# A change to a kernel

A Trainium2 kernel in Tile. Each change is traced through the code before it is run; then its result is given, and at the end why.

## The inputs

From the reference program:

~~~python
D_MODEL = 1024
BATCH = 1
SEQ = 2048
DEPTH = 1
D_MIX = D_MODEL
HEAD_DIM = 64
A_WIDTH = D_MIX // 4
A_BLOCKS = A_WIDTH // HEAD_DIM
A_BLOCK = HEAD_DIM
CONV_W = 4
LRU_C = 8.0
B_WIDTH = 3 * D_MIX // 8
B_HEADS = B_WIDTH // HEAD_DIM
B_DK = HEAD_DIM
B_DV = HEAD_DIM
B_FDIM = B_HEADS * B_DK
CHUNK = 64
C_WIDTH = D_MIX - A_WIDTH - B_WIDTH
C_HEADS = C_WIDTH // HEAD_DIM
C_HEAD = HEAD_DIM
C_LORA_W = 64
C_LORA_A = 64
C_LORA_G = 128
C_COLS = 3 * C_WIDTH + C_LORA_W + C_LORA_A + C_LORA_G
P_SIZES = (A_WIDTH, A_WIDTH, B_FDIM, B_FDIM, B_WIDTH, B_WIDTH, C_COLS)
P_WIDTH = 2 * A_WIDTH + 2 * B_FDIM + 2 * B_WIDTH + C_COLS
D_FF = -(-8 * D_MODEL // (3 * 256)) * 256
NORM_EPS = 1e-6
GN_EPS = 64e-5
kernel_name = 'hybrid_rglru_hgrn2_rwkv7_block'
_first_inputs = setup_inputs
_narrow_inputs = setup_inputs
~~~

The reference program's inputs, by name, type and shape:

~~~text
x: float32 [1, 2048, 1024]
c: float32 [1, 1024]
norm1_g: float32 [1, 1024]
norm2_g: float32 [1, 1024]
ada_w: float32 [1, 1024, 6144]
ada_b: float32 [1, 6144]
w_in: float32 [1, 1024, 3456]
conv_w: float32 [1, 4, 256]
conv_b: float32 [1, 256]
rg_w: float32 [1, 4, 64, 64]
rg_b: float32 [1, 256]
ig_w: float32 [1, 4, 64, 64]
ig_b: float32 [1, 256]
lru_lam: float32 [1, 256]
hgrn_lb: float32 [1, 384]
rwkv_mu: float32 [1, 1408]
rwkv_w0: float32 [1, 384]
rwkv_w_up: float32 [1, 64, 384]
rwkv_a0: float32 [1, 384]
rwkv_a_up: float32 [1, 64, 384]
rwkv_g_up: float32 [1, 128, 384]
rwkv_k_k: float32 [1, 384]
rwkv_k_a: float32 [1, 384]
rwkv_r_k: float32 [1, 6, 64]
rwkv_lnx_w: float32 [1, 384]
rwkv_lnx_b: float32 [1, 384]
mix_beta: float32 [1, 1024]
w_out: float32 [1, 1024, 1024]
ffn_w_gate: float32 [1, 1024, 2816]
ffn_w_up: float32 [1, 1024, 2816]
ffn_w_down: float32 [1, 2816, 1024]
final_g: float32 [1024]
~~~

## The kernel

This version passes the check below.

~~~python
from contextlib import contextmanager
from itertools import chain, islice, zip_longest
import numpy as np
import concourse.bass as bass
import concourse.tile as tile
from concourse import mybir
from concourse._compat import with_exitstack
F = mybir.dt.float32
R = mybir.dt.float32r
I8 = mybir.dt.int8
AF = mybir.ActivationFunctionType
OP = mybir.AluOpType
PSUM = bass.MemoryType.PSUM
T = 2048
D = 1024
FF = 2816
TB = 512
KC = D // 128
NB = T // TB
NF = FF // 128
NIN = 27
NCH = TB // 64
NG = TB // 128
EPS = 1e-6
GN_EPS = 64e-5
DEC = 0.6065306597126334
PCOLS = {}
IN_ORDER = (25, 26, 19, 16, 22, 7, 4, 10, 13, 0, 2, 20, 17, 23, 8, 5, 11, 14, 1, 3, 21, 18, 24, 9, 6, 12, 15)
def _param_cols():
    n = 0
    for name, k in (("c", 8), ("n1", 8), ("n2", 8), ("ada_b", 48), ("conv_w", 8), ("conv_b", 2), ("rg_b", 2),
                    ("ig_b", 2), ("lam", 2), ("lb", 3), ("mu", 11), ("w0", 3), ("a0", 3), ("k_k", 3), ("k_a", 3),
                    ("r_k", 3), ("lnx_w", 3), ("lnx_b", 3), ("beta", 8), ("final_g", 8)):
        PCOLS[name] = (n, n + k)
        n += k
    return n
NPAR = _param_cols()
@with_exitstack
def hybrid_kernel(ctx, tc, x, par, ada_w, w_in, rgw, igw, w_up, a_up, g_up, w_out,
                  w_gate, w_upf, w_down, cst, msk, out):
    nc = tc.nc
    V, A, G, PE, SP = nc.vector, nc.scalar, nc.gpsimd, nc.tensor, nc.sync
    cp = ctx.enter_context(tc.tile_pool(name="cp", bufs=1))
    dp = ctx.enter_context(tc.tile_pool(name="dp", bufs=1))
    mp = ctx.enter_context(tc.tile_pool(name="mp", bufs=1))
    pp = ctx.enter_context(tc.tile_pool(name="pp", bufs=1, space=PSUM))
    clock = {"feed": 0, "mix": 1000000, "dense": 2000000}
    @contextmanager
    def level(name):
        outer = tc.cur_priority
        tc.cur_priority = clock[name]
        yield
        clock[name] = tc.cur_priority
        tc.cur_priority = outer
    def act(o, i, f=AF.Copy, **k):
        return A.activation(o, i, f, **k)
    def stt(o, a, s, b, op0, op1):
        return V.scalar_tensor_tensor(o, a, s, b, op0=op0, op1=op1)
    def ts(o, a, s1, s2, op0, op1):
        return V.tensor_scalar(o, a, s1, s2, op0=op0, op1=op1)
    NBUF = {"tr": 10, "th": 8}
    def tile_of(tag, dt=F):
        return mp.tile([128, 520], dt, name=tag, bufs=NBUF[tag])
    def tr_():
        return tile_of("tr")[:, 0:TB]
    def tr65_():
        return tile_of("tr").rearrange("p (c t) -> p c t", t=65)
    def th_():
        return tile_of("th")[:, 0:TB]
    def bank(tag, bufs):
        return pp.tile([128, 512], F, name=tag, bufs=bufs)
    def pm_():
        return bank("pm", 2)
    def ph_():
        return bank("ph", 2)
    def xs_():
        return dp.tile([128, TB], F, name="xs", bufs=11)
    def parts_():
        return dp.tile([128, TB], R, name="hh", bufs=16), dp.tile([128, TB], R, name="hl", bufs=16)
    P = cp.tile([128, NPAR], F, name="P")
    SP.dma_start(P, par)
    def pc(name, i=0):
        a, b = PCOLS[name]
        assert a + i < b
        return P[:, a + i:a + i + 1]
    def pcs(name):
        a, b = PCOLS[name]
        return P[:, a:b]
    C = mp.tile([128, 384 + 520], F, name="C")
    SP.dma_start(C, cst[:, 128:])
    ident = C[:, 0:128]
    cen = C[:, 128:256]
    gmask = C[:, 256:384]
    d0 = C[:, 384:904]
    M = mp.tile([128, 6, TB // 2], I8, name="M")
    def raw_w(src):
        w = dp.tile([128, TB], F, name="wr", bufs=3)
        SP.dma_start(w[:, :src.shape[1]], src)
        return w
    for l in range(0, 6, 2):
        V.tensor_copy(M[:, l:l + 2, :].rearrange("p l t -> p (l t)"), raw_w(msk[:, l * TB // 2:l * TB // 2 + TB]))
    cs = cp.tile([128, 8], F, name="cs")
    act(cs, pcs("c"), AF.Sigmoid)
    V.tensor_mul(cs, cs, pcs("c"))
    ab = PCOLS["ada_b"][0]
    Q = cp.tile([128, 80], F, name="Q")
    A1, B1 = Q[:, 64:72], Q[:, 72:80]
    aones = cp.tile([128, 128], R, name="aones")
    V.memset(aones.bitcast(F), 1.0)
    bones = cp.tile([128, 128], R, name="bones")
    V.tensor_copy(bones, raw_w(cst[:, 0:128])[:, 0:128])
    ones = cp.tile([128, 128], F, name="ones")
    V.memset(ones, 1.0)
    epsc = cp.tile([128, 3], F, name="epsc")
    V.memset(epsc[:, 0:1], EPS)
    V.memset(epsc[:, 1:2], GN_EPS)
    V.memset(epsc[:, 2:3], 1e-12)
    eps_n, eps_g, eps_k = epsc[:, 0:1], epsc[:, 1:2], epsc[:, 2:3]
    Q2 = cp.tile([128, 32], F, name="Q2")
    omu, nkk, oka, lb, olb = Q[:, 0:11], Q[:, 11:14], Q[:, 14:17], Q[:, 17:20], Q[:, 20:23]
    sp, nsp8, sp8 = Q[:, 24:26], Q[:, 26:28], Q[:, 28:30]
    s1, s2, s3 = Q[:, 32:35], Q[:, 35:38], Q[:, 38:41]
    A2, B2, G1, G2 = Q2[:, 0:8], Q2[:, 8:16], Q2[:, 16:24], Q2[:, 24:32]
    ts(omu, pcs("mu"), -1.0, 1.0, OP.mult, OP.add)
    ts(nkk, pcs("k_k"), -1.0, None, OP.mult, OP.bypass)
    ts(oka, pcs("k_a"), -1.0, 1.0, OP.mult, OP.add)
    V.tensor_sub(s1, pcs("lb"), pcs("lb"))
    act(s1, s1, AF.Exp)
    V.reciprocal(s2, s1)
    V.tensor_mul(s1, s1, s2)
    V.tensor_sub(lb, s1, s1)
    ts(olb, lb, -1.0, 1.0, OP.mult, OP.add)
    act(s1[:, 0:2], pcs("lam"), AF.Abs)
    act(s1[:, 0:2], s1[:, 0:2], AF.Exp, scale=-1.0)
    ts(s2[:, 0:2], s1[:, 0:2], 1.0, None, OP.add, OP.bypass)
    act(s3[:, 0:2], s2[:, 0:2], AF.Ln)
    ts(s2[:, 0:2], s2[:, 0:2], -1.0, None, OP.add, OP.bypass)
    ts(sp, s2[:, 0:2], 0.0, None, OP.is_equal, OP.bypass)
    V.tensor_add(s2[:, 0:2], s2[:, 0:2], sp)
    V.tensor_add(s3[:, 0:2], s3[:, 0:2], sp)
    V.reciprocal(s2[:, 0:2], s2[:, 0:2])
    V.tensor_mul(s3[:, 0:2], s3[:, 0:2], s2[:, 0:2])
    V.tensor_mul(s3[:, 0:2], s3[:, 0:2], s1[:, 0:2])
    ts(s2[:, 0:2], pcs("lam"), -1.0, 0.0, OP.mult, OP.max)
    V.tensor_add(sp, s2[:, 0:2], s3[:, 0:2])
    ts(nsp8, sp, -8.0, None, OP.mult, OP.bypass)
    ts(sp8, sp, 8.0, None, OP.mult, OP.bypass)
    wau = mp.tile([128, 384], F, name="wau")
    SP.dma_start(wau[0:64], w_up)
    SP.dma_start(wau[64:128], a_up)
    gup = mp.tile([128, 384], F, name="gup")
    SP.dma_start(gup, g_up)
    rgt = mp.tile([128, 2, 128], F, name="rgt")
    igt = mp.tile([128, 2, 128], F, name="igt")
    for j in range(2):
        SP.dma_start(rgt[:, j, :], rgw[j])
        SP.dma_start(igt[:, j, :], igw[j])
    ADA = {0: B1, 1: A1, 2: G1, 3: B2, 4: A2, 5: G2}
    def ada_tile(w, part, half, k):
        c = part * D + half * 512
        SP.dma_start(w, ada_w[k * 128:(k + 1) * 128, c:c + 512])
    def ada_scale(part):
        if part in (1, 4):
            dst = ADA[part]
            stt(dst, dst, 1.0, pcs("n1" if part == 1 else "n2"), OP.add, OP.mult)
    def ada_pe(part, half, tile):
        h = slice(half * 4, half * 4 + 4)
        dst, o = ADA[part], ab + part * 8
        p = ph_()
        for k in range(KC):
            w = tile()
            ada_tile(w, part, half, k)
            for j in range(4):
                PE.matmul(p[:, j:j + 1], w[:, j * 128:(j + 1) * 128], cs[:, k:k + 1], start=(k == 0 and j == 0),
                          stop=False, skip_group_check=True)
            yield
        V.tensor_add(dst[:, h], p[:, 0:4], P[:, o:o + 8][:, h])
    def ada_dve(part, half, tile):
        h = slice(half * 4, half * 4 + 4)
        dst, o = ADA[part], ab + part * 8
        with level("feed"):
            acc = xs_()
        for k in range(KC):
            with level("feed"):
                w = tile()
                ada_tile(w, part, half, k)
                if k:
                    stt(acc, w, cs[:, k:k + 1], acc, OP.mult, OP.add)
                else:
                    ts(acc, w, cs[:, k:k + 1], None, OP.mult, OP.bypass)
            yield
        with level("feed"):
            p = bank("pd", 2)
            for j in range(4):
                PE.matmul(p[:, j:j + 1], acc[:, j * 128:(j + 1) * 128], ones[:, 0:1], start=(j == 0), stop=False,
                          skip_group_check=True)
            V.tensor_add(dst[:, h], p[:, 0:4], P[:, o:o + 8][:, h])
    def ada_rest():
        for part in range(2, 6):
            for half in range(2):
                yield from ada_dve(part, half, lambda: dp.tile([128, TB], F, name="wr", bufs=3))
            with level("feed"):
                ada_scale(part)
    def split(src, hi, lo):
        act(hi, src)
        G.tensor_sub(lo, src, hi.bitcast(F))
    def split_v(src, hi, lo):
        act(hi, src)
        V.tensor_sub(lo, src, hi.bitcast(F))
    def w_parts():
        return dp.tile([128, TB], R, name="wh", bufs=4), dp.tile([128, TB], R, name="wl", bufs=4)
    def load_w(src, fn):
        ws = []
        with level("feed"):
            for c in range(0, src.shape[1], TB):
                n = min(TB, src.shape[1] - c)
                w = raw_w(src[:, c:c + n])
                hi, lo = w_parts()
                fn(w[:, :n], hi[:, :n], lo[:, :n])
                ws.append((hi, lo))
        return ws
    def project(h, ws):
        p = bank("pd", 2)
        n, tot = 0, 3 * len(h)
        with level("dense"):
            for k, (hh, hl) in enumerate(h):
                wh, wl = ws[k // 4]
                c = slice((k % 4) * 128, (k % 4 + 1) * 128)
                for a, b in ((wh, hh), (wh, hl), (wl, hh)):
                    PE.matmul(p, a[:, c], b, start=(n == 0), stop=(n == tot - 1))
                    n += 1
        return p
    def blocksum(src, p, tag):
        hi = tile_of(tag, R)[:, 0:TB]
        lo = tile_of(tag, R)[:, 0:TB]
        split_v(src, hi, lo)
        PE.matmul(p, bones, hi, start=True, stop=False)
        return p, PE.matmul(p, bones, lo, start=False, stop=True)
    def order(i, j):
        tc.add_manual_dep(i.ins, j.ins.name,
                          mybir.DependencyInfo(mybir.DependencyClass.NoSync, mybir.DependencyReason.DATA),
                          reason="order")
    def rsqrt_of(r, p, scale, eps):
        p, mm = p
        table = A.preload_act_table_set("natural_log_exp_and_others")
        order(table, mm)
        order(act(r, p, AF.Ln, scale=scale, bias=eps), table)
        act(r, r, AF.Exp, scale=-0.5)
        return r
    def square_sum(s, t):
        q = xs_()
        act(q, t, AF.Square)
        if s is None:
            return q
        V.tensor_add(s, s, q)
        return s
    def rstd_of(s):
        hi, lo = w_parts()
        split_v(s, hi, lo)
        p = bank("pd", 2)
        PE.matmul(p, aones, hi, start=True, stop=False)
        mm = PE.matmul(p, aones, lo, start=False, stop=True)
        r = dp.tile([128, TB], F, name="rstd", bufs=2)
        return rsqrt_of(r, (p, mm), 1.0 / D, eps_n)
    def load_x(src, b, k):
        t = xs_()
        SP.dma_start(t, src[k, :, b * TB:(b + 1) * TB])
        return t
    def x_stats(bs, step):
        for b in bs:
            s = None
            for k in range(KC):
                with level("feed"):
                    s = square_sum(s, load_x(x, b, k))
                if k % step == step - 1:
                    yield
            with level("feed"):
                RS[b] = rstd_of(s)
    def make_h(xt, rs, gain, shift):
        hs = []
        def low(k, t, hi, lo):
            stt(lo, t, shift[:, k:k + 1], hi.bitcast(F), OP.add, OP.subtract)
            hs.append((hi, lo))
        todo = []
        for k in range(KC):
            t = xs_()
            stt(t, xt(k), gain[:, k:k + 1], rs, OP.mult, OP.mult)
            hi, lo = parts_()
            act(hi, t, AF.Identity, bias=shift[:, k:k + 1])
            todo.append((k, t, hi, lo))
            if k > 1:
                low(*todo.pop(0))
        for a in todo:
            low(*a)
        return hs
    pcar = cp.tile([128, 11], F, name="pcar")
    V.memset(pcar, 0.0)
    Hc = cp.tile([128, 3, 64], F, name="Hc")
    V.memset(Hc, 0.0)
    pd = tc.dram_tile([NIN, 128, T], F, name="pd")
    yd = tc.dram_tile([KC, 128, T], F, name="yd")
    def load_p(t, c, b):
        SP.dma_start(t, pd[c, :, b * TB:(b + 1) * TB])
        return t
    def shifted(b, i, t):
        p = tile_of("tr")
        V.tensor_copy(p[:, 7:8], pcar[:, i:i + 1])
        load_p(p[:, 8:520], 16 + i, b)
        V.tensor_copy(pcar[:, i:i + 1], p[:, 519:520])
        act(t, p[:, 8:520], AF.Copy, scale=omu[:, i:i + 1])
        stt(t, p[:, 7:519], pc("mu", i), t, OP.mult, OP.add)
        return t
    def lora(b):
        t1 = mp.tile([128, TB], F, name="l1", bufs=1)
        shifted(b, 9, t1)
        act(t1[0:64], t1[0:64], AF.Tanh)
        t2 = mp.tile([128, TB], F, name="l2", bufs=1)
        shifted(b, 10, t2)
        act(t2, t2, AF.Sigmoid)
        return t1, t2
    HD = ((slice(0, 64), slice(64, 128)), (slice(64, 128), slice(0, 64)))
    def after(i, j):
        tc.add_manual_dep(i.ins, j.ins.name,
                          mybir.DependencyInfo(mybir.DependencyClass.NoSync, mybir.DependencyReason.DATA),
                          reason="a whole-array product between two row tiles")
    def c64(t):
        return t.rearrange("p (c t) -> p c t", t=64)
    def rwkv(b, pr, lr):
        cols = slice(pr * 128, (pr + 1) * 128)
        l1, l2 = lr
        k = shifted(b, 3 + pr, tr_())
        pz = pm_()
        PE.matmul(pz, wau[0:64, cols], l1[0:64], start=True, stop=True)
        sc = tr65_()
        V.memset(sc[:, :, 0:1], 0.0)
        act(sc[:, :, 1:65], c64(pz), AF.Sigmoid, bias=pc("w0", pr))
        pz = pm_()
        PE.matmul(pz, wau[64:128, cols], l1[64:128], start=True, stop=True)
        a = tr_()
        act(a, pz, AF.Sigmoid, bias=pc("a0", pr))
        cum = tr65_()
        V.tensor_tensor_scan(cum.rearrange("p c t -> p (c t)"), d0, sc.rearrange("p c t -> p (c t)"), 0.0,
                             op0=OP.mult, op1=OP.add)
        E = tr65_()
        act(E, cum, AF.Exp, scale=-DEC)
        Ei = tr_()
        act(c64(Ei), cum[:, :, 1:65], AF.Exp, scale=DEC)
        sq = tr_()
        act(sq, k, AF.Square, scale=pc("k_k", pr))
        rn = rsqrt_of(sq, blocksum(sq, pm_(), "tr"), 1.0, eps_k)
        kap = tr_()
        stt(kap, k, nkk[:, pr:pr + 1], rn, OP.mult, OP.mult)
        KG = mp.tile([128, 2, NCH, 128], F, name="KG", bufs=1)
        BK = mp.tile([128, NCH, 128], F, name="BK", bufs=1)
        GB = mp.tile([128, NCH, 128], F, name="GB", bufs=1)
        VS = mp.tile([128, 2, NCH, 64], F, name="VS", bufs=1)
        for e in range(2):
            s, o = HD[e]
            V.tensor_mul(KG[s, e, :, 0:64], c64(kap)[s], E[s, :, 0:64])
        stt(kap, kap, -1.0, a, OP.mult, OP.mult)
        for e in range(2):
            s, o = HD[e]
            V.tensor_mul(BK[s, :, e * 64:e * 64 + 64], c64(kap)[s], c64(Ei)[s])
        ts(a, a, pc("k_a", pr), oka[:, pr:pr + 1], OP.mult, OP.add)
        V.tensor_mul(k, k, a)
        for e in range(2):
            s, o = HD[e]
            V.tensor_mul(BK[s, :, 64 - e * 64:128 - e * 64], c64(k)[s], c64(Ei)[s])
        r = shifted(b, pr, tr_())
        for e in range(2):
            s, o = HD[e]
            V.tensor_mul(KG[s, e, :, 64:128], c64(r)[s], E[s, :, 1:65])
        we = mp.tile([128, NCH], F, name="we", bufs=2)
        V.tensor_copy(we, E[:, :, 64])
        stt(r, r, pc("r_k", pr), k, OP.mult, OP.mult)
        v = shifted(b, 6 + pr, tr_())
        pb, _ = blocksum(r, pm_(), "tr")
        p = pm_()
        for g in range(NG):
            PE.matmul(p[:, g * 128:(g + 1) * 128], v[:, g * 128:(g + 1) * 128], cen, start=True, stop=True)
        p4 = p.rearrange("p (g v) -> p g v", v=128)
        for e in range(2):
            s, o = HD[e]
            for par in range(2):
                src = p4[par * 64:par * 64 + 64, :, e * 64:e * 64 + 64]
                if e:
                    V.tensor_copy(VS[o, e, par:NCH:2, :], src)
                else:
                    act(VS[o, e, par:NCH:2, :], src)
        bonus = v
        V.tensor_mul(bonus, v, pb)
        for q in range(0, NCH, 4):
            for e in range(2):
                s, o = HD[e]
                p = pm_()
                for c in range(q, q + 4):
                    PE.matmul(p[:, (c - q) * 128:(c - q + 1) * 128], BK[s, c, :], KG[s, e, c, :], start=True, stop=True)
                pv = p.rearrange("p (c t) -> p c t", t=128)
                V.tensor_mul(GB[s, q:q + 4, :], pv[s], gmask[s, None, :].to_broadcast([64, 4, 128]))
                V.tensor_mul(KG[o, e, q:q + 4, :], pv[o], gmask[o, None, :].to_broadcast([64, 4, 128]))
        for q in range(0, NCH, 4):
            p = pm_()
            for c in range(q, q + 4):
                PE.transpose(p[:, (c - q) * 128:(c - q + 1) * 128], BK[:, c, :], ident)
            act(BK[:, q:q + 4, :], p.rearrange("p (c t) -> p c t", t=128))
        nd = tc.dram_tile([128, NCH, 64], F, name=f"nd{b}_{pr}")
        SP.dma_start(nd, GB[:, :, 0:64])
        NL = mp.tile([32, 32, 32], F, name="NL", bufs=1)
        for blk in range(4):
            b2 = blk % 2
            SP.dma_start(NL[blk * NCH:(blk + 1) * NCH],
                         nd[32 * blk:32 * blk + 32, :, 32 * b2:32 * b2 + 32].rearrange("j c i -> c j i"))
        V.memset(NL.rearrange("p a b -> p (a b)")[:, 0:1024:33], 1.0)
        for j in range(1, 31):
            n = 31 - j
            tmp = mp.tile([32, 240], F, name="ftmp", bufs=1)
            tv = tmp[:, :n * j].rearrange("p (c i) -> p c i", i=n)
            V.tensor_mul(tv, NL[:, 0:j, j:j + 1].to_broadcast([32, j, n]),
                         NL[:, j:j + 1, j + 1:32].to_broadcast([32, j, n]))
            V.tensor_add(NL[:, 0:j, j + 1:32], NL[:, 0:j, j + 1:32], tv)
        xd = tc.dram_tile([32, 32, 32], F, name=f"xd{b}_{pr}")
        SP.dma_start(xd, NL)
        for blk in range(4):
            b2 = blk % 2
            SP.dma_start(GB[32 * blk:32 * blk + 32, :, 32 * b2:32 * b2 + 32],
                         xd[blk * NCH:(blk + 1) * NCH].rearrange("l c i -> c l i"))
        XT = tr_().rearrange("p (two c t) -> p two c t", two=2, t=32)
        X1, TTt = XT[:, 0], XT[:, 1]
        for e in range(2):
            lo, up = slice(64 * e, 64 * e + 32), slice(64 * e + 32, 64 * e + 64)
            for c in range(NCH):
                V.transpose(X1[lo, c, :], GB[lo, c, 0:32])
            p = pm_()
            pv = p.rearrange("p (c t) -> p c t", t=64)
            for c in range(NCH):
                PE.matmul(pv[up, c, 0:32], GB[lo, c, 32:64], X1[lo, c, :], start=True, stop=True)
            V.tensor_copy(TTt[up], pv[up, :, 0:32])
            p = pm_()
            pv = p.rearrange("p (c t) -> p c t", t=64)
            for c in range(NCH):
                PE.matmul(pv[lo, c, 0:32], TTt[up, c, :], GB[up, c, 32:64], start=True, stop=True)
            V.tensor_copy(GB[lo, :, 32:64], pv[lo, :, 0:32])
        for e in range(2):
            s, o = HD[e]
            V.tensor_copy(VS[s, e, 0, :], Hc[s, pr, :])
        py = bank("py", 1)
        for c in range(NCH):
            pcn = pp.tile([128, 3, 64], F, name="pc", bufs=1)
            for e in range(2):
                s, o = HD[e]
                PE.matmul(pcn[s, 0, :], KG[:, e, c, 0:64], VS[:, e, c, :], start=True, stop=True)
            hw = mp.tile([128, 64], F, name="hw", bufs=2)
            w = we[:, c:c + 1]
            for e in range(2):
                s, o = HD[e]
                act(hw[s], VS[s, e, c, :], AF.Copy, scale=w[s])
            rs = mp.tile([128, 64], F, name="rs", bufs=2)
            V.tensor_copy(rs, pcn[:, 0, :])
            prev = None
            for e in range(2):
                s, o = HD[e]
                i1 = PE.matmul(pcn[s, 1, :], GB[s, c, 0:64], rs[s], start=True, stop=True)
                if prev is not None:
                    after(i1, prev)
                prev = PE.matmul(py[s, c * 64:c * 64 + 64], VS[:, e, c, :], KG[:, e, c, 64:128], start=(c == 0),
                                 stop=False, skip_group_check=True)
                after(prev, i1)
            V.tensor_copy(VS[0:64, 0, c, :], pcn[0:64, 1, :])
            V.tensor_copy(VS[64:128, 1, c, :], pcn[64:128, 1, :])
            last = None
            for e in range(2):
                s, o = HD[e]
                i1 = PE.matmul(py[s, c * 64:c * 64 + 64], VS[s, e, c, :], GB[s, c, 64:128], start=False, stop=True,
                               skip_group_check=True)
                i2 = PE.matmul(pcn[s, 2, :], BK[:, c, e * 64:e * 64 + 64], VS[:, e, c, :], start=True, stop=True)
                after(i2, i1)
                if last is not None:
                    after(i1, last)
                last = i2
            for e in range(2):
                s, o = HD[e]
                dst = VS[s, e, c + 1, :] if c + 1 < NCH else Hc[s, pr, :]
                stt(dst, pcn[s, 2, :], w[s], hw[s], OP.mult, OP.add)
        y = tr_()
        act(y, py)
        sq = tr_()
        act(sq, y, AF.Square)
        rn = rsqrt_of(sq, blocksum(sq, pm_(), "tr"), 1.0 / 64, eps_g)
        V.tensor_mul(y, y, rn)
        ts(y, y, pc("lnx_w", pr), pc("lnx_b", pr), OP.mult, OP.add)
        V.tensor_add(y, y, bonus)
        pg = pm_()
        PE.matmul(pg, gup[:, cols], l2, start=True, stop=True)
        stt(y, pg, pc("beta", 5 + pr), y, OP.mult, OP.mult)
        SP.dma_start(yd[5 + pr, :, b * TB:(b + 1) * TB], y)
    Sc = cp.tile([128, 3, 64], F, name="Sc")
    V.memset(Sc, 0.0)
    def hgrn(b, pr):
        p = load_p(th_(), 7 + pr, b)
        f = th_()
        act(f, p, AF.Sigmoid)
        k = th_()
        act(k, p, AF.Sigmoid, scale=-1.0)
        ts(f, f, olb[:, pr:pr + 1], lb[:, pr:pr + 1], OP.mult, OP.add)
        ts(k, k, olb[:, pr:pr + 1], None, OP.mult, OP.bypass)
        p = load_p(th_(), 4 + pr, b)
        q = th_()
        stt(q, p, 0.125, f, OP.mult, OP.mult)
        qk = th_()
        stt(qk, p, 0.125, k, OP.mult, OP.mult)
        v = load_p(th_(), 10 + pr, b)
        pb, _ = blocksum(qk, ph_(), "th")
        od = qk
        V.tensor_mul(od, v, pb)
        VS = mp.tile([128, 2, NCH, 64], F, name="VS2", bufs=1)
        AQ = mp.tile([128, 2, NCH, 64], F, name="AQ", bufs=1)
        p = ph_()
        for g in range(NG):
            PE.transpose(p[:, g * 128:(g + 1) * 128], v[:, g * 128:(g + 1) * 128], ident)
        p4 = p.rearrange("p (g v) -> p g v", v=128)
        for e in range(2):
            s, o = HD[e]
            for par in range(2):
                act(VS[o, e, par:NCH:2, :], p4[par * 64:par * 64 + 64, :, e * 64:e * 64 + 64])
        dl = th_()
        dv, off = f, 0
        for l in range(6):
            w = 1 << l
            nb = TB // (2 * w)
            qv = q.rearrange("p (n two w) -> p n two w", two=2, w=w)
            kv = k.rearrange("p (n two w) -> p n two w", two=2, w=w)
            ev = dv.rearrange("p (n two) -> p n two", two=2)
            p = ph_(), ph_()
            nc_ = 32 // w
            for c in range(NCH):
                for e in range(2):
                    s, o = HD[e]
                    PE.matmul(p[e][o, c * 32:c * 32 + 32], k[s, c * 64:c * 64 + 64],
                              qv[s, c * nc_:(c + 1) * nc_, 1, :], start=True, stop=True)
            for e in range(2):
                s, o = HD[e]
                if l == 0:
                    V.memset(AQ[o, e], 0.0)
                A_ = AQ[o, e].rearrange("p c t -> p (c t)").rearrange("p (n two w) -> p n two w", two=2, w=w)
                V.copy_predicated(A_[:, :, 1, :], M[o, l, :].rearrange("p (n w) -> p n w", w=w),
                                  p[e][o, 0:TB // 2].rearrange("p (n w) -> p n w", w=w))
            V.tensor_mul(qv[:, :, 1, :], qv[:, :, 1, :], ev[:, :, 0:1].to_broadcast([128, nb, w]))
            G.tensor_mul(kv[:, :, 0, :], kv[:, :, 0, :], ev[:, :, 1:2].to_broadcast([128, nb, w]))
            nd = dl[:, off:off + nb]
            G.tensor_mul(nd, ev[:, :, 0], ev[:, :, 1])
            dv, off = nd, off + nb
        for e in range(2):
            s, o = HD[e]
            act(AQ[s, e], c64(q)[s])
        KT = c64(th_())
        p = ph_()
        for g in range(NG):
            PE.transpose(p[:, g * 128:(g + 1) * 128], k[:, g * 128:(g + 1) * 128], ident)
        p4 = p.rearrange("p (g v) -> p g v", v=128)
        for e in range(2):
            s, o = HD[e]
            for par in range(2):
                act(KT[o, par:NCH:2, :], p4[par * 64:par * 64 + 64, :, e * 64:e * 64 + 64])
        for e in range(2):
            s, o = HD[e]
            p = ph_()
            for c in range(NCH):
                PE.matmul(p[s, c * 64:c * 64 + 64], KT[o, c, :], VS[o, e, c, :], start=True, stop=True)
            V.tensor_copy(VS[s, e, 0, :], Sc[s, pr, :])
            for c in range(NCH):
                dst = VS[s, e, c + 1, :] if c + 1 < NCH else Sc[s, pr, :]
                stt(dst, VS[s, e, c, :], dv[s, c:c + 1], p[s, c * 64:c * 64 + 64], OP.mult, OP.add)
        po = ph_()
        for e in range(2):
            s, o = HD[e]
            for c in range(NCH):
                PE.matmul(po[s, c * 64:c * 64 + 64], VS[:, e, c, :], AQ[:, e, c, :], start=True, stop=True)
        V.tensor_add(od, od, po)
        sq = th_()
        act(sq, od, AF.Square)
        rn = rsqrt_of(sq, blocksum(sq, ph_(), "th"), 1.0 / 64, eps_n)
        V.tensor_mul(od, od, rn)
        p = load_p(th_(), 13 + pr, b)
        sg = th_()
        act(sg, p, AF.Sigmoid)
        V.tensor_mul(sg, p, sg)
        stt(od, od, pc("beta", 2 + pr), sg, OP.mult, OP.mult)
        SP.dma_start(yd[2 + pr, :, b * TB:(b + 1) * TB], od)
    ccar = cp.tile([128, 2, 3], F, name="ccar")
    V.memset(ccar, 0.0)
    hcar = cp.tile([128, 2], F, name="hcar")
    V.memset(hcar, 0.0)
    def rglru(b, j):
        up = tile_of("th")
        V.tensor_copy(up[:, 5:8], ccar[:, j, :])
        load_p(up[:, 8:520], j, b)
        V.tensor_copy(ccar[:, j, :], up[:, 517:520])
        up = up[:, 5:520]
        u = th_()
        ts(u, up[:, 0:TB], pc("conv_w", j), pc("conv_b", j), OP.mult, OP.add)
        for i in range(1, 4):
            stt(u, up[:, i:i + TB], pc("conv_w", 2 * i + j), u, OP.mult, OP.add)
        p = ph_()
        PE.matmul(p, rgt[:, j, :], u, start=True, stop=True)
        r = th_()
        act(r, p, AF.Sigmoid, bias=pc("rg_b", j))
        p = ph_()
        PE.matmul(p, igt[:, j, :], u, start=True, stop=True)
        i_ = th_()
        act(i_, p, AF.Sigmoid, bias=pc("ig_b", j))
        V.tensor_mul(u, u, i_)
        th = i_
        act(th, r, AF.Tanh, scale=sp8[:, j:j + 1])
        a = th_()
        act(a, r, AF.Exp, scale=nsp8[:, j:j + 1])
        act(r, a, AF.Square)
        stt(th, r, 1.0, th, OP.add, OP.mult)
        act(th, th, AF.Sqrt)
        if b == 0:
            V.memset(th[:, 0:1], 1.0)
        V.tensor_mul(u, u, th)
        y = th_()
        V.tensor_tensor_scan(y, a, u, hcar[:, j:j + 1], op0=OP.mult, op1=OP.add)
        V.tensor_copy(hcar[:, j:j + 1], y[:, TB - 1:TB])
        p = load_p(th_(), 2 + j, b)
        g = th_()
        act(g, p, AF.Square)
        ts(g, g, 0.044715, 1.0, OP.mult, OP.add)
        V.tensor_mul(g, p, g)
        act(g, g, AF.Sigmoid, scale=1.5957691216057308)
        V.tensor_mul(g, p, g)
        V.tensor_mul(y, y, g)
        sq = th_()
        act(sq, y, AF.Square)
        rn = rsqrt_of(sq, blocksum(sq, ph_(), "th"), 1.0 / 64, eps_n)
        stt(y, y, pc("beta", j), rn, OP.mult, OP.mult)
        SP.dma_start(yd[j, :, b * TB:(b + 1) * TB], y)
    def w_in_products(h, cols, side):
        for n, c in enumerate(cols):
            ws = load_w(w_in[c], split if len(h) > 1 else split_v)
            for i, b in enumerate(h):
                p = project(h[b], ws)
                with level("feed"):
                    t = xs_()
                    if (n + i) % 2:
                        act(t, p)
                    else:
                        V.tensor_copy(t, p)
                    SP.dma_start(pd[c, :, b * TB:(b + 1) * TB], t)
                next(side, None)
    def mixers(b):
        with level("mix"):
            lr = lora(b)
            rwkv(b, 0, lr)
            hgrn(b, 0)
            rglru(b, 0)
            rwkv(b, 1, lr)
            hgrn(b, 1)
            rglru(b, 1)
            rwkv(b, 2, lr)
            hgrn(b, 2)
    def load_y(b):
        ys = []
        for k in range(KC):
            t = load_x(yd, b, k)
            y = parts_()
            split(t, *y)
            ys.append(y)
        return ys
    def w_out_products(b, ys, before):
        x1, s = [], None
        for d in range(KC):
            ws = load_w(w_out[d], split)
            t = load_x(x, b, d)
            p = project(ys, ws)
            stt(t, p, G1[:, d:d + 1], t, OP.mult, OP.add)
            if d == 0:
                before()
            s = square_sum(s, t)
            x1.append(t)
        return x1, rstd_of(s)
    def ffn_up(h, f):
        p = project(h, load_w(w_gate[f], split))
        t = xs_()
        act(t, p, AF.Silu)
        p = project(h, load_w(w_upf[f], split))
        V.tensor_mul(t, p, t)
        g = parts_()
        split(t, *g)
        return g
    def ffn(b, x1, rs):
        h = make_h(lambda k: x1[k], rs, A2, B2)
        gs, s, ys = [], None, None
        for f0 in range(0, NF, 4):
            n = min(4, NF - f0)
            while len(gs) < min(f0 + n + (2 if f0 + n + 2 >= NF else 1), NF):
                gs.append(ffn_up(h, len(gs)))
            if len(gs) == NF and ys is None and b + 1 < NB:
                ys = load_y(b + 1)
            for d in range(KC):
                p = project(gs[f0:f0 + n], load_w(w_down[d][:, f0 * 128:(f0 + n) * 128], split))
                stt(x1[d], p, G2[:, d:d + 1], x1[d], OP.mult, OP.add)
                if f0 + n == NF:
                    s = square_sum(s, x1[d])
        def final_norm():
            rs = rstd_of(s)
            for d in range(KC):
                stt(x1[d], x1[d], pc("final_g", d), rs, OP.mult, OP.mult)
                SP.dma_start(out[d, :, b * TB:(b + 1) * TB], x1[d])
        return ys, final_norm
    def drain(it):
        for _ in it:
            pass
    RS = {}
    with level("feed"):
        xt, xsum = [], None
        for k in range(KC):
            xt.append(load_x(x, 0, k))
            xsum = square_sum(xsum, xt[k])
        RS[0] = rstd_of(xsum)
        drain(zip_longest(ada_pe(1, 0, tr_), ada_dve(0, 0, th_), ada_dve(1, 1, tr_), ada_dve(0, 1, th_)))
        ada_scale(1)
    def norm1(b):
        with level("feed"):
            return make_h((lambda k: xt[k]) if b == 0 else (lambda k: load_x(x, b, k)), RS.pop(b), A1, B1)
    side = ada_rest()
    NT = 4
    for b0 in range(0, NB, 2):
        h = {b0: norm1(b0)}
        if b0 + 1 < NB:
            nh = 8 if b0 == 0 else 3
            head, rest = IN_ORDER[:nh], IN_ORDER[nh:-NT]
            ahead = x_stats([b0 + 1] if b0 == 0 else [], 2)
            w_in_products(h, head, chain(ahead, side))
            drain(ahead)
            h1 = {b0 + 1: norm1(b0 + 1)}
            w_in_products(h1, head, side)
            h.update(h1)
            ahead = x_stats(range(b0 + 2, min(b0 + 4, NB)), 1)
            w_in_products(h, rest, chain(islice(side, 16), ahead, side))
            drain(ahead)
            w_in_products({b0: h[b0]}, IN_ORDER[-NT:], side)
            w_in_products(h1, IN_ORDER[-NT:], side)
        else:
            w_in_products(h, IN_ORDER, side)
    drain(side)
    mixers(0)
    with level("feed"):
        ys, before = load_y(0), lambda: None
    for b in range(NB):
        if b + 1 < NB:
            mixers(b + 1)
        with level("feed"):
            ys, before = ffn(b, *w_out_products(b, ys, before))
    before()
def _arrays(inputs):
    f = {k: np.asarray(v) for k, v in inputs.items()}
    cols = {"c": f["c"], "n1": f["norm1_g"], "n2": f["norm2_g"], "ada_b": f["ada_b"], "conv_w": f["conv_w"],
            "conv_b": f["conv_b"], "rg_b": f["rg_b"], "ig_b": f["ig_b"], "lam": f["lru_lam"], "lb": f["hgrn_lb"],
            "mu": f["rwkv_mu"], "w0": f["rwkv_w0"], "a0": f["rwkv_a0"], "k_k": f["rwkv_k_k"], "k_a": f["rwkv_k_a"],
            "r_k": f["rwkv_r_k"], "lnx_w": f["rwkv_lnx_w"], "lnx_b": f["rwkv_lnx_b"], "beta": f["mix_beta"],
            "final_g": f["final_g"]}
    par = np.concatenate([cols[n].reshape(-1, 128) for n in PCOLS], axis=0).T
    def chunks(w):
        k, n = w.shape
        return w.reshape(k // 128, 128, n // 128, 128).transpose(2, 1, 0, 3).reshape(n // 128, 128, k)
    def diag(w):
        o = np.zeros((2, 128, 128), w.dtype)
        for j in range(2):
            o[j, :64, :64] = w[2 * j]
            o[j, 64:, 64:] = w[2 * j + 1]
        return o
    cst = np.zeros((128, 512 + 520), np.float32)
    i = np.arange(128)
    same = (i[:, None] // 64 == i[None, :] // 64).astype(np.float32)
    cst[:, 128:256] = np.eye(128)
    cst[:, 0:128] = same
    cst[:, 256:384] = np.eye(128) - same / 64
    s, t = (i % 64)[:, None], np.arange(64)[None, :]
    cst[:, 384:448] = s < t
    cst[:, 448:512] = s <= t
    cst[:, 512:] = (np.arange(520) % 65 != 0)[None, :]
    msk = []
    for l in range(6):
        m = ((s < t) & (((s ^ t) >> l) == 1)).reshape(128, 64 >> (l + 1), 2, 1 << l)[:, :, 1, :].reshape(128, 1, 32)
        msk.append(np.tile(m, (1, NCH, 1)).reshape(128, TB // 2))
    msk = np.concatenate(msk, axis=1).astype(np.float32)
    a = {"x": f["x"][0].T.reshape(KC, 128, T), "par": par, "ada_w": f["ada_w"][0],
         "w_in": chunks(f["w_in"][0]), "rgw": diag(f["rg_w"][0]), "igw": diag(f["ig_w"][0]),
         "w_up": f["rwkv_w_up"][0], "a_up": f["rwkv_a_up"][0], "g_up": f["rwkv_g_up"][0], "w_out": chunks(f["w_out"][0]),
         "w_gate": chunks(f["ffn_w_gate"][0]), "w_upf": chunks(f["ffn_w_up"][0]), "w_down": chunks(f["ffn_w_down"][0]),
         "cst": cst, "msk": msk}
    return {k: np.ascontiguousarray(v) for k, v in a.items()}
def kernel(**inputs):
    import concourse.bacc as bacc
    from concourse.bass_utils import run_bass_kernel_spmd
    nc = bacc.Bacc("TRN2", target_bir_lowering=False, num_devices=1)
    arrays = {f"in_{k}": v for k, v in _arrays(inputs).items()}
    args = [nc.dram_tensor(k, v.shape, mybir.dt.from_np(v.dtype), kind="ExternalInput").ap()
            for k, v in arrays.items()]
    args.append(nc.dram_tensor("out", (KC, 128, T), F, kind="ExternalOutput").ap())
    with tile.TileContext(nc) as tc:
        hybrid_kernel(tc, *args)
    r = run_bass_kernel_spmd(nc, [arrays], core_ids=[0])
    return np.ascontiguousarray(r.results[0]["out"].reshape(D, T).T).reshape(1, T, D)
~~~

## The check

Each version is built for the chip and then run in the instruction-level simulator with its race detector on. The run must end, and the outputs must be finite and agree with the reference within bounds. A version can fail by a data race, a semaphore race, a deadlock, NaN or inf, wrong values, a read of memory that it has not written, or a refusal by the build. The simulator fills memory that was never written with NaN and refuses most reads of bytes that still belong to an earlier tile. Tile gives a tile its slot at its first write; tiles of one tag take their slots in the order in which the code first writes them, while other ready work may be reordered; a deadlock over slots is found when the kernel is built. The race detector takes semaphore waits and drains, with what follows from them, as order. Queue order serves between TensorE's matmuls and transposes, except in the row-tile case below; on another engine it does not order a compute instruction's write after an earlier compute instruction's read, whatever the distance. It also counts as data races, when nothing orders them, two engines on one PSUM bank and 32-partition quadrant, reads included; two matmuls from different row tiles of one tiling mode into one bank and quadrant; and two Pool instructions in which different Q7 cores both read or both write the same 16 partitions, the cores being counted from each operand's start partition. A wait on an engine's compute instruction covers its earlier compute instructions. Most reads of SBUF or PSUM bytes last written under another tensor's name are refused, padding included.

## Change 1, to the kernel above

~~~diff
--- before.py
+++ after.py
@@ -201,6 +201,7 @@
                 yield from ada_dve(part, half, lambda: dp.tile([128, TB], F, name="wr", bufs=3))
             with level("feed"):
                 ada_scale(part)
+    ALL, HALVES = slice(0, TB), (slice(0, TB // 2), slice(TB // 2, TB))
     def split(src, hi, lo):
         act(hi, src)
         G.tensor_sub(lo, src, hi.bitcast(F))
@@ -219,15 +220,15 @@
                 fn(w[:, :n], hi[:, :n], lo[:, :n])
                 ws.append((hi, lo))
         return ws
-    def project(h, ws):
-        p = bank("pd", 2)
+    def project(h, ws, sl=ALL):
+        p = bank("pd", 2)[:, sl]
         n, tot = 0, 3 * len(h)
         with level("dense"):
             for k, (hh, hl) in enumerate(h):
                 wh, wl = ws[k // 4]
                 c = slice((k % 4) * 128, (k % 4 + 1) * 128)
                 for a, b in ((wh, hh), (wh, hl), (wl, hh)):
-                    PE.matmul(p, a[:, c], b, start=(n == 0), stop=(n == tot - 1))
+                    PE.matmul(p, a[:, c], b[:, sl], start=(n == 0), stop=(n == tot - 1))
                     n += 1
         return p
     def blocksum(src, p, tag):
@@ -239,29 +240,32 @@
     def order(i, j):
         tc.add_manual_dep(i.ins, j.ins.name,
                           mybir.DependencyInfo(mybir.DependencyClass.NoSync, mybir.DependencyReason.DATA),
-                          reason="order")
+                          reason="order of issue")
     def rsqrt_of(r, p, scale, eps):
         p, mm = p
-        table = A.preload_act_table_set("natural_log_exp_and_others")
+        table = A.preload_act_table_set("natural_log")
         order(table, mm)
         order(act(r, p, AF.Ln, scale=scale, bias=eps), table)
         act(r, r, AF.Exp, scale=-0.5)
         return r
-    def square_sum(s, t):
-        q = xs_()
-        act(q, t, AF.Square)
+    def square_sum(s, t, sl=ALL):
+        q = dp.tile([128, TB], F, name="sum", bufs=1) if s is None else xs_()
+        act(q[:, sl], t[:, sl], AF.Square)
         if s is None:
             return q
-        V.tensor_add(s, s, q)
+        V.tensor_add(s[:, sl], s[:, sl], q[:, sl])
         return s
-    def rstd_of(s):
+    def rstd_of(s, sl=ALL, r=None):
         hi, lo = w_parts()
-        split_v(s, hi, lo)
-        p = bank("pd", 2)
+        hi, lo = hi[:, sl], lo[:, sl]
+        split_v(s[:, sl], hi, lo)
+        p = bank("pd", 2)[:, sl]
         PE.matmul(p, aones, hi, start=True, stop=False)
         mm = PE.matmul(p, aones, lo, start=False, stop=True)
-        r = dp.tile([128, TB], F, name="rstd", bufs=2)
-        return rsqrt_of(r, (p, mm), 1.0 / D, eps_n)
+        if r is None:
+            r = dp.tile([128, TB], F, name="rstd", bufs=2)
+        rsqrt_of(r[:, sl], (p, mm), 1.0 / D, eps_n)
+        return r
     def load_x(src, b, k):
         t = xs_()
         SP.dma_start(t, src[k, :, b * TB:(b + 1) * TB])
@@ -276,17 +280,18 @@
                     yield
             with level("feed"):
                 RS[b] = rstd_of(s)
-    def make_h(xt, rs, gain, shift):
-        hs = []
+    def make_h(xt, rs, gain, shift, sl=ALL, hs=None):
+        hs = [] if hs is None else hs
         def low(k, t, hi, lo):
-            stt(lo, t, shift[:, k:k + 1], hi.bitcast(F), OP.add, OP.subtract)
-            hs.append((hi, lo))
+            stt(lo[:, sl], t[:, sl], shift[:, k:k + 1], hi[:, sl].bitcast(F), OP.add, OP.subtract)
         todo = []
         for k in range(KC):
             t = xs_()
-            stt(t, xt(k), gain[:, k:k + 1], rs, OP.mult, OP.mult)
-            hi, lo = parts_()
-            act(hi, t, AF.Identity, bias=shift[:, k:k + 1])
+            stt(t[:, sl], xt(k)[:, sl], gain[:, k:k + 1], rs[:, sl], OP.mult, OP.mult)
+            if k == len(hs):
+                hs.append(parts_())
+            hi, lo = hs[k]
+            act(hi[:, sl], t[:, sl], AF.Identity, bias=shift[:, k:k + 1])
             todo.append((k, t, hi, lo))
             if k > 1:
                 low(*todo.pop(0))
@@ -669,7 +674,7 @@
         return ys
     def w_out_products(b, ys, before):
         x1, s = [], None
-        for d in range(KC):
+        for d in range(KC - NHALF):
             ws = load_w(w_out[d], split)
             t = load_x(x, b, d)
             p = project(ys, ws)
@@ -678,23 +683,39 @@
                 before()
             s = square_sum(s, t)
             x1.append(t)
-        return x1, rstd_of(s)
-    def ffn_up(h, f):
-        p = project(h, load_w(w_gate[f], split))
-        t = xs_()
-        act(t, p, AF.Silu)
-        p = project(h, load_w(w_upf[f], split))
-        V.tensor_mul(t, p, t)
-        g = parts_()
-        split(t, *g)
-        return g
-    def ffn(b, x1, rs):
-        h = make_h(lambda k: x1[k], rs, A2, B2)
-        gs, s, ys = [], None, None
+        rs, h = None, None
+        for sl in HALVES:
+            for d in range(KC - NHALF, KC):
+                ws = load_w(w_out[d], split)
+                if len(x1) == d:
+                    x1.append(load_x(x, b, d))
+                t = x1[d]
+                p = project(ys, ws, sl)
+                stt(t[:, sl], p, G1[:, d:d + 1], t[:, sl], OP.mult, OP.add)
+                square_sum(s, t, sl)
+            rs = rstd_of(s, sl, rs)
+            h = make_h(lambda k: x1[k], rs, A2, B2, sl, h)
+        return x1, h
+    def ffn_up(h, fs, parts=(ALL,)):
+        gs = {}
+        for sl in parts:
+            for f in fs:
+                p = project(h, load_w(w_gate[f], split), sl)
+                t = xs_()[:, sl]
+                act(t, p, AF.Silu)
+                p = project(h, load_w(w_upf[f], split), sl)
+                V.tensor_mul(t, p, t)
+                if f not in gs:
+                    gs[f] = parts_()
+                hi, lo = gs[f]
+                split(t, hi[:, sl], lo[:, sl])
+        return list(gs.values())
+    def ffn(b, x1, h):
+        gs, s, ys = ffn_up(h, (0, 1), HALVES), None, None
         for f0 in range(0, NF, 4):
             n = min(4, NF - f0)
             while len(gs) < min(f0 + n + (2 if f0 + n + 2 >= NF else 1), NF):
-                gs.append(ffn_up(h, len(gs)))
+                gs += ffn_up(h, (len(gs),))
             if len(gs) == NF and ys is None and b + 1 < NB:
                 ys = load_y(b + 1)
             for d in range(KC):
@@ -725,6 +746,7 @@
             return make_h((lambda k: xt[k]) if b == 0 else (lambda k: load_x(x, b, k)), RS.pop(b), A1, B1)
     side = ada_rest()
     NT = 4
+    NHALF = 3
     for b0 in range(0, NB, 2):
         h = {b0: norm1(b0)}
         if b0 + 1 < NB:
~~~

### Trace

1. The hunks in order.
 - `ALL, HALVES` are two slice constants.
 - `project` gains `sl`, with `p = bank("pd", 2)[:, sl]` and moving operand `b[:, sl]`.
 - `order` has a new reason text.
 - `rsqrt_of` preloads "natural_log" instead of "natural_log_exp_and_others".
 - `square_sum` puts its running sum in new tag "sum", bufs=1, no longer in "xs".
 - `rstd_of` works on a slice and may fill a given `r`.
 - `make_h` works on a slice and may refill given `hs`.
 - `w_out_products` does d = 0..4 whole, then d = 5..7 once per half, each followed by `rstd_of` and `make_h`.
 - `ffn_up` takes a list of f and slices; `ffn` receives h.
 - `NHALF = 3` is set in the body.

2. Names. Is anything used before it is bound? `ALL` stands above `project`, `square_sum`, `rstd_of`, `make_h` and `ffn_up`, whose defaults read it. `NHALF` is a closure variable read only when `w_out_products` runs, after `NHALF = 3`. `w_out_products` returns `x1, h`, and `ffn(b, x1, h)` takes those two. All are bound.

3. Space. The new tag adds 512 × 4 = 2048 bytes.
 - dp: 3 + 11 + 16 + 16 + 4 + 4 + 2 + 1 = 57 tiles of 2048 = 116736.
 - mp: tr and th 18 × 2080 = 37440; C 3616; M 1536; wau and gup 3072; rgt and igt 2048; l1 and l2 4096; KG 8192; BK, GB, VS 12288; we 64; NL 4096; ftmp 960; hw and rs 1024; VS2 and AQ 8192. Total 86624.
 - cp: P 556, cs 32, Q 320, three 512 squares, epsc 12, Q2 128, pcar 44, Hc and Sc 1536, ccar 24, hcar 8, about 4196.
 
 The sum is 207556, against about 208 KiB. About 5200 bytes remain, and rounding of the small tiles takes only a few hundred. It fits.

4. One "sum" slot: can two sums be alive at once? The first trip `xsum` ends at `RS[0] = rstd_of(xsum)`. `x_stats` holds s from k=0 to `RS[b] = rstd_of(s)`, one b after another, and `drain(ahead)` finishes it. In between, `w_in_products` and `ada_rest` call no `square_sum`. In `ffn(b)`, s starts at the last f0 (20), d=0, and is read in `final_norm`. That closure runs as `before()` in the next `w_out_products`, and there the order is stt, `if d == 0: before()`, then `square_sum(s, t)` with s None. The old sum's last reader is therefore written before the new sum's first write. For the last b, `before()` runs after the loop. There is no cycle on this slot.

5. "xs", 11 slots. When block b+1 begins, eight old x1 and t of d=0 are held, nine; `before()` takes none. In the half phase x1 reaches 8 and each `square_sum` takes one q: nine. In `make_h`, `low` lags by two, so t0, t1 and t2 are alive with eight x1: exactly 11. t3 waits for `low(0)`, which is written before it. The sum itself no longer draws on this tag, so the opening, with eight xt and three `acc`, also reaches 11 and no more.

6. "hh"/"hl", 16 slots. ys holds 8 and is needed until half 1, d=7. h now takes 8 during half 0, exactly 16. Does anything else ask before ys is free? Next come g0 and g1 in `ffn_up(h, (0, 1), HALVES)`, first written after every product that reads ys. Earlier, when h takes slots, gs 20 and 21 of the previous block must be gone; their last `project` precedes `before()`. At f0=16 gs runs to 22: six live plus eight h is 14; `load_y` then follows the last reader of h, giving six plus eight. These counts close.

7. Weight and bank slots. `load_w` of a 1024-column source takes two wh and two wl; `rstd_of` takes one more pair after the weights for d=7. Four slots rotate in code order, each user ending in a matmul written before the next claim. "pd" has two banks: one product, its stt, then the next. Half 0's `rstd_of` bank is read by Ln before half 1's later banks reuse it. No one needs a later bank to release an earlier one.

8. PSUM bits. A half product writes columns 0–255 or 256–511 with start on its first matmul. The Trainium skill on PSUM says first_mm clears the whole 2 KiB bank over the written quadrants. Could that destroy another group? Each `project` or `rstd_of` call takes its own bank tile, and one group of 24 matmuls (8 × 3) lives in it. Readers take `p`, already sliced, so the unwritten half is not read.

9. Unwritten SBUF bytes. For sl = 0:256, the x1[5..7] tiles are loaded whole by `load_x`, under `if len(x1) == d` only, so half 1 does not reload and wipe half 0. `square_sum` adds into s[:, sl], whole from d=0..4. `split_v(s[:, sl], hi, lo)` fills only that half and the matmuls read only that half. `rs` half 0 is written before `make_h` half 0 reads `rs[:, sl]`; half 1 gets the same tile through `r`. h[k] half 0 is written on trip 0 by `if k == len(hs)`; on trip 1 len is 8, so `hs[k]` is reused. `ffn_up` reads h[:, sl] only for the half in hand.

10. `ffn_up` values. For f=0,1 over two halves, `gs[f]` is made on the first half and filled on the second; dict order is 0, 1. Then `gs += ffn_up(h, (len(gs),))` makes f=2,3,4 until len is 5, as the loop demands at f0=0. `project(gs[0:4], ...)` reads whole tiles, both halves written. The arithmetic of d=5..7 is unchanged per column, and s gets every d once per column: 5 whole plus 3 per half.

11. Orders between engines. `G.tensor_sub(lo, src, hi.bitcast(F))` runs on 256 columns from partition 0, so each Q7 core keeps its own 16 partitions. Half-tile writes after reads, such as s half 1 after ACT reads half 0, are disjoint, and accesses to the same bytes are tracked by Tile. The slices start at byte 0 or 1024, element-aligned.

12. The table. Ln is followed by `act(r, r, AF.Exp, scale=-0.5)`. Would Exp run with a set lacking it? The Trainium skill on ScalarE says a missing function gives garbage without a fault, but that a pass puts a load before each activation that needs one. That makes an extra switch, not a wrong value. Whether "natural_log" is a known set name is in no printed line; its list is given by example. This stays open as a build risk.

13. Weighing. No printed line gives an unordered access, an unwritten read or a slot cycle. The riskiest new access is the second-half refill of h and rstd, closed by `hi, lo = hs[k]` and `rs = rstd_of(s, sl, rs)`. The remaining doubt is the table name, then the exact fit of 16 part slots. The forecast is that the version should pass.

Verdict before the run: it passes the check (chance of passing: 80 in 100).

### Result

The version passed the check.

## Why change 1 passed

A near version deadlocked:

~~~text
DeadlockException: Deadlock detected!
Tile wr_10167 (needed by I-10168, InstDMACopy from kernel.py::98) is waiting for a slot of tag 'wr' (without tag= or offset=, a tile's tag is its name) of pool 'dp' (bufs=3); all of that tag's slots are held by wr_10149, wr_10155, wr_10161.
Tile wh_10151 (needed by I-10153, InstActivation from kernel.py::56) is waiting for a slot of tag 'wh' (without tag= or offset=, a tile's tag is its name) of pool 'dp' (bufs=4); all of that tag's slots are held by wh_10127, wh_10133, wh_10139, wh_10145.
If the tiles on a line above must be live at the same time, raise bufs= for their tag or give some of them another tag.
[cut]
~~~

From that version to this one:

~~~diff
--- before.py
+++ after.py
@@ -250,5 +250,5 @@
         return r
     def square_sum(s, t, sl=ALL):
-        q = xs_()
+        q = dp.tile([128, TB], F, name="sum", bufs=1) if s is None else xs_()
         act(q[:, sl], t[:, sl], AF.Square)
         if s is None:
@@ -698,15 +698,17 @@
         return x1, h
     def ffn_up(h, fs, parts=(ALL,)):
-        ws = [(load_w(w_gate[f], split), load_w(w_upf[f], split)) for f in fs]
-        ts_ = [xs_() for f in fs]
-        gs = [parts_() for f in fs]
+        gs = {}
         for sl in parts:
-            for (wg, wu), t, (hi, lo) in zip(ws, ts_, gs):
-                p = project(h, wg, sl)
-                act(t[:, sl], p, AF.Silu)
-                p = project(h, wu, sl)
-                V.tensor_mul(t[:, sl], p, t[:, sl])
-                split(t[:, sl], hi[:, sl], lo[:, sl])
-        return gs
+            for f in fs:
+                p = project(h, load_w(w_gate[f], split), sl)
+                t = xs_()[:, sl]
+                act(t, p, AF.Silu)
+                p = project(h, load_w(w_upf[f], split), sl)
+                V.tensor_mul(t, p, t)
+                if f not in gs:
+                    gs[f] = parts_()
+                hi, lo = gs[f]
+                split(t, hi[:, sl], lo[:, sl])
+        return list(gs.values())
     def ffn(b, x1, h):
         gs, s, ys = ffn_up(h, (0, 1), HALVES), None, None
~~~

The near version broke at weight staging in `ffn_up`. Tags "wh" and "wl" have 4 slots; `load_w` of a 1024-column source takes two of each. In this version `p = project(h, load_w(w_gate[f], split), sl)` puts the matmuls that read a pair of tiles before the next `load_w`, and each half loads its weights again. Gate plus up fill four slots, and an earlier pair can always be released.

The near version built `ws = [(load_w(w_gate[f], split), load_w(w_upf[f], split)) for f in fs]` first. For `fs = (0, 1)` that is 4 loads, 8 pairs, before any `project`. The message agrees: four "wh" tiles held, `wh_10151` waiting. The ids step by 6, so `wh_10151` is likely the fifth and `wr_10167` the eighth of those loads. "wr" then stalls too: its three tiles wait for the splits behind the missing "wh" slots.

The rule is in the check's account of Tile (slot at first write, one tag in code order) and in the message. Moving the running sum to tag "sum" differs as well, but the printed message shows no "xs" or "sum" wait. That it is needed was not run.

On a chip. No chip run of this version is shown, and a pass in the simulator leaves that open.

The trace in hindsight. Step 7 decided it: "each user ending in a matmul written before the next claim" is the property the near version lacked, though the step did not count `ffn_up` or the "wr" slots itself. As a statement about every user it is too broad: one `load_w` claims both its pairs before either is read, and in `w_in_products` the call `next(side, None)` can run `rstd_of`, which claims a pair between the two products of one `ws`. At most three pairs must then be live, so the slot conclusion stands. Step 8 is false in "one group of 24 matmuls (8 × 3) lives in it" for every `project` or `rstd_of` call: `rstd_of` issues 2, and the `w_down` products 4 × 3 = 12 or 2 × 3 = 6; the bank conclusion stands. Recounted and right: 207556 bytes with about 5200 left, 11 "xs" slots, 16 part slots. The pass settles step 12's open name: the build accepted "natural_log". It also settles the fit of steps 3, 5 and 6.

To carry over. When a change makes a helper work in parts, count how many tiles of each staging tag are first written before the first reader that frees one, and compare with `bufs`. Loading again per part keeps that count low where hoisting the loads does not.
